# A change to a kernel

A Trainium2 kernel in raw Bass. Each change is traced through the code before it is run; then its result is given, and at the end why.

## The inputs

From the reference program:

~~~python
D_MODEL = 1024
BATCH = 1
SEQ = 1024
DEPTH = 1
HEAD_DIM = 64
FOX_HEADS = 8
FOX_WIDTH = FOX_HEADS * HEAD_DIM
MLSTM_HEADS = 8
MLSTM_QK_DIM = 32
MLSTM_V_DIM = 64
MLSTM_QK_WIDTH = MLSTM_HEADS * MLSTM_QK_DIM
MLSTM_V_WIDTH = MLSTM_HEADS * MLSTM_V_DIM
MIX_WIDTH = FOX_WIDTH + MLSTM_V_WIDTH
CONV_WIDTH = 4
FOX_BLOCK = 128
MLSTM_CHUNK = 64
SPLIT_WIDTHS = (FOX_WIDTH, FOX_WIDTH, FOX_WIDTH, FOX_HEADS,
                MLSTM_QK_WIDTH, MLSTM_QK_WIDTH, MLSTM_V_WIDTH,
                MLSTM_HEADS, MLSTM_HEADS, MLSTM_V_WIDTH)
IN_PROJ_WIDTH = sum(SPLIT_WIDTHS)
N_EXPERTS = 32
TOP_K = 4
D_EXPERT = D_MODEL
SWIGLU_ALPHA = 1.702
SWIGLU_LIMIT = 7.0
MOE_BLOCK = 128
NORM_EPS = 1e-5
kernel_name = "hymba_fox_mlstm_moe_layer"
_drawn_inputs = setup_inputs
def setup_inputs(seed: int = 0) -> dict:
    key = jax.random.key(seed)
    ks = jax.random.split(key, 20)
    n = jax.random.normal
    L = DEPTH
    return {
        "x": n(ks[0], (BATCH, SEQ, D_MODEL), jnp.float32),
        "attn_norm_w": 1.0 + 0.02 * n(ks[1], (L, D_MODEL), jnp.float32),
        "w_in": n(ks[2], (L, D_MODEL, IN_PROJ_WIDTH), jnp.float32) * D_MODEL ** -0.5,
        "fox_f_bias": 3.0 + 0.5 * n(ks[3], (L, FOX_HEADS), jnp.float32),
        "fox_q_norm_w": 1.0 + 0.02 * n(ks[4], (L, HEAD_DIM), jnp.float32),
        "fox_k_norm_w": 1.0 + 0.02 * n(ks[5], (L, HEAD_DIM), jnp.float32),
        "fox_out_norm_w": 1.0 + 0.02 * n(ks[6], (L, FOX_WIDTH), jnp.float32),
        "mlstm_conv_w": 0.5 * n(ks[7], (L, CONV_WIDTH, 2 * MLSTM_QK_WIDTH), jnp.float32),
        "mlstm_i_bias": 0.1 * n(ks[8], (L, MLSTM_HEADS), jnp.float32),
        "mlstm_f_bias": 3.0 + 0.5 * n(ks[9], (L, MLSTM_HEADS), jnp.float32),
        "mlstm_out_norm_w": 1.0 + 0.02 * n(ks[10], (L, MLSTM_V_WIDTH), jnp.float32),
        "w_out": n(ks[11], (L, MIX_WIDTH, D_MODEL), jnp.float32) * MIX_WIDTH ** -0.5,
        "moe_norm_w": 1.0 + 0.02 * n(ks[12], (L, D_MODEL), jnp.float32),
        "router_w": n(ks[13], (L, D_MODEL, N_EXPERTS), jnp.float32) * D_MODEL ** -0.5,
        "router_b": 0.01 * n(ks[14], (L, N_EXPERTS), jnp.float32),
        "expert_w_gate_up": n(ks[15], (L, N_EXPERTS, D_MODEL, 2 * D_EXPERT), jnp.float32) * D_MODEL ** -0.5,
        "expert_b_gate_up": 0.01 * n(ks[16], (L, N_EXPERTS, 2 * D_EXPERT), jnp.float32),
        "expert_w_down": n(ks[17], (L, N_EXPERTS, D_EXPERT, D_MODEL), jnp.float32) * D_EXPERT ** -0.5,
        "expert_b_down": 0.01 * n(ks[18], (L, N_EXPERTS, D_MODEL), jnp.float32),
    }
def setup_inputs(seed=0):
    import zlib
    import numpy as np
    out = dict(_drawn_inputs(seed))
    spreads = {}
    factors = {'mlstm_i_bias': 8.0, 'expert_b_gate_up': 8.0, 'expert_b_down': 8.0}
    for name, (base, spread) in spreads.items():
        noise = np.random.default_rng([zlib.crc32(name.encode()), seed]).standard_normal(out[name].shape)
        drawn = base * np.exp(spread * noise) if base else spread * noise
        out[name] = __import__('jax').numpy.asarray(drawn.astype(out[name].dtype))
    for name, factor in factors.items():
        out[name] = (out[name] * factor).astype(out[name].dtype)
    return out
~~~

## The kernel

This version passes the check below. Parts that the changes do not touch are left out, as marked.

~~~python
from contextlib import ExitStack
import concourse.bass as bass
from concourse import mybir
P = 128
D = 1024
S = 1024
TT = S // P
KT = D // P
H = 8
HD = 64
QK = 32
AUG = HD + 2
VA = HD + 1
NE = 32
TOPK = 4
CH = 512
W_IN = 3096
EPS = 1e-5
ALPHA = 1.702
LIMIT = 7.0
# ... lines 21 to 26 stand in the diff
C_FQ, C_FK, C_FV, C_FF, C_MQ, C_MV, C_MI, C_MF, C_MO = 0, 512, 1024, 1536, 1544, 2056, 2568, 2576, 2584
def layer_kernel(nc, A, out):
    f32, f32r, i32, u32 = mybir.dt.float32, mybir.dt.float32r, mybir.dt.int32, mybir.dt.uint32
    ALU, ACT, AX = mybir.AluOpType, mybir.ActivationFunctionType, mybir.AxisListType
    X = AX.X
    base = (nc.sbuf_base + 63) // 64 * 64
    KB = 1024
    A_X = base
    A_W = A_X + 64 * KB
    A_RAW = A_W + 64 * KB
    A_E = A_RAW + 48 * KB
    class Region:
        def __init__(self, at, size):
            self.at, self.end = at, at + size
        def take(self, name, shape, dt=f32):
            n = 4
            for d in shape[1:]:
                n *= d
            t = nc.alloc_sbuf_tensor_at(name, shape, dt, offset=self.at)
            self.at += (n + 63) // 64 * 64
            assert self.at <= self.end, name
            return t
# ... lines 49 to 54 left out
    RAW = Region(A_RAW, 48 * KB).take("RAW", [P, 3, KT, CH])
    left = nc.sbuf_usable_end - A_E
    ext = Region(A_E, left)
    ident = ext.take("ident", [P, P])
    ones = ext.take("ones", [P, P])
    before = ext.take("before", [P, P])
    causal = ext.take("causal", [P, P])
    causalT = ext.take("causalT", [P, P])
    half = ext.take("half", [P, H])
# ... lines 64 to 69 stand in the diff
    xin = r1.take("xin", [P, 2, D])
    xn = r1.take("xn", [P, 2, D])
    r1b = Region(E0, 16 * KB + 256)
    zg = r1b.take("zg", [P, S])
# ... lines 74 to 76 left out
    SR = 3
# ... lines 78 to 91 left out
    ps = [bank_pairs[i // 2][:, (i % 2) * CH:(i % 2 + 1) * CH] for i in range(8)]
    def pair(i, n):
        return bank_pairs[i][:, 0:n]
    def dram(name, shape, dt=f32):
        return nc.dram_tensor(name, shape, dt, kind="Internal").ap()
    dQ, dK = dram("dQ", [S, H * AUG]), dram("dK", [S, H * AUG])
    dV, dMV, dMO = dram("dV", [S, CH]), dram("dMV", [S, CH]), dram("dMO", [S, CH])
    dQK = dram("dQK", [4 * P, S])
# ... lines 100 to 106 stand in the diff
    w_out = A["w_out"][0].rearrange("(k p) n -> p k n", p=P)
    out2 = out.rearrange("b s d -> (b s) d")
    held = []
    def sem(name):
# ... lines 111 to 125 left out
    def chain(eng, name):
        s, n = sem(name), [0]
        def link(ins):
            n[0] += 1
            ins.then_inc(s, 1)
            eng.wait_ge(s, n[0])
# ... lines 132 to 148 left out
    def stage1():
        s_x = [sem("s1_x0"), sem("s1_x1")]
        s_c, s_zero, s_gw, s_qkw = sem("s1_const"), sem("s1_zero"), sem("s1_gatew"), sem("s1_qkw")
        s_wb = sem("s1_wb")
        s_ss, s_rstd, s_xn, s_tp, s_hi, s_hT = (sem("s1_" + n) for n in ("ss", "rstd", "xn", "tp", "hi", "hT"))
        s_ghi, s_g = sem("s1_ghi"), sem("s1_g")
        s_raw = [sem("s1_raw0"), sem("s1_raw1")]
        s_whi, s_w, s_wused = sem("s1_whi"), sem("s1_w"), sem("s1_wused")
# ... lines 157 to 164 left out
        with nc.Block() as block:
            @block.sync
            def _(sp):
# ... lines 168 to 182 left out
                for u in UNITS:
# ... lines 184 to 188 left out
                    src = stage[:, u % SR].rearrange("p h c -> p (h c)")
# ... lines 190 to 192 left out
                    else:
                        sp.wait_ge(s_staged, u - 2 * TT + 1)
                        to = {"v": dV, "mv": dMV, "mo": dMO}
                        dst = to[kind][tok(j), :] if kind in to else dQK[tok(j // 2), (j % 2) * CH:(j % 2 + 1) * CH]
# ... lines 197 to 237 left out
            def _(act):
                link = chain(act, "s1_act")
                def split_hi(n):
                    act.wait_ge(s_raw[n % 2], 16 * (n // 2 + 1))
                    if n >= 2:
                        act.wait_ge(s_wused, n - 1)
                    act.activation(WH[:, n % 2], RAW[:, n % 2], ACT.Copy).then_inc(s_whi, 1)
# ... lines 245 to 264 left out
                for u in UNITS:
# ... lines 266 to 275 left out
                    else:
                        staged_wait(act, u)
                        fn = ACT.Sigmoid if kind == "mo" else ACT.Copy
                        dst = stage[:, u % SR].rearrange("p h c -> p (h c)")[:, 0:CH]
# ... lines 280 to 284 left out
            def _(dve):
                link = chain(dve, "s1_dve")
                def split_lo(n):
                    dve.wait_ge(s_whi, n + 1)
                    dve.tensor_tensor(WL[:, n % 2], RAW[:, n % 2], WH[:, n % 2].bitcast(f32), ALU.subtract).then_inc(s_w, 1)
# ... lines 290 to 415 left out
    MY = r2r.take("MY", [P, TT, CH])
# ... lines 417 to 435 left out
        s_u, s_cw, s_v, s_w, s_mo = s2("u"), s2("convw"), s2("values"), s2("outw"), [s2("mo0"), s2("mo1")]
        s_qzero, s_qz, s_uz, s_sel, s_vone = s2("qzero"), s2("qz"), s2("uz"), s2("sel"), s2("vone")
        s_cv, s_sg, s_qk, s_kt, s_ktok = s2("conv"), s2("sig"), s2("qkt"), s2("kt"), s2("ktok")
# ... lines 439 to 441 left out
        s_y, s_ysq, s_ysum, s_rs, s_done, s_mow = s2("y"), s2("ysq"), s2("ysum"), s2("rs"), s2("done"), s2("mow")
# ... lines 443 to 498 left out
                def spread(t):
                    if t >= 2:
                        act.wait_ge(s_S, t - 1)
                    for h in range(H):
                        rows = slice(32 * (h % 4), 32 * (h % 4) + 32)
                        last = act.activation(QZ[rows, t % 2, h], QKT[rows, h // 4, tok(t)], ACT.Copy)
                    last.then_inc(s_qz, 1)
# ... lines 506 to 672 left out
    def stage3():
# ... lines 674 to 679 left out
        s_pv, s_o, s_fsq, s_fsum, s_mix, s_hi = s3("pv"), s3("o"), s3("fsq"), s3("fsum"), s3("mix"), s3("hi")
        s_ri, s_zero, s_filled = s3("ri"), s3("zero"), s3("filled")
        with nc.Block() as block:
            @block.sync
            def _(sp):
                for i in range(2 * TT):
                    if i >= 2:
                        sp.wait_ge(s_qkt, i - 1)
                    src = dK if i < TT else dQ
# ... lines 689 to 805 left out
            def _(pe):
# ... lines 807 to 838 left out
                def mixed(t):
                    pe.wait_ge(s_mix, t + 1)
                    free_banks(USER_OF["m", t])
                    for k in range(KT):
                        src = mixf[:, t % 2, k * P:(k + 1) * P] if k < 4 else MY[:, t, (k - 4) * P:(k - 3) * P]
# ... lines 844 to 867 left out
    wb4 = r4.take("wb4", [P, D])
    xr = r4.take("xr", [P, 2, D])
    h2T = r4.take("h2T", [P, KT, P])
    sqr4 = Region(A_RAW, 4 * KB).take("sqr4", [P, D])
# ... lines 872 to 878 stand in the diff
    x1 = r4e.take("x1", [P, 2, D])
    h2 = r4e.take("h2", [P, 2, D])
    rw = r4e.take("rw", [P, KT, NE])
    rb = r4e.take("rb", [P, NE])
    logits = r4e.take("logits", [P, TT, NE])
    def stage4():
        def s4(n):
            return sem("s4_" + n)
        s_raw, s_wb, s_rw, s_x, s_st = [s4("raw0"), s4("raw1")], s4("wb"), s4("rw"), [s4("x0"), s4("x1")], [s4("st0"), s4("st1")]
        s_sh = [s4("sh0"), s4("sh1")]
        s_hi, s_w, s_out, s_x1, s_ss, s_rs, s_h2, s_T, s_h2T, s_l, s_lg = (s4(n) for n in ("hi", "w", "out", "x1d", "ss", "rs", "h2", "T", "h2T", "l", "lg"))
        with nc.Block() as block:
            @block.sync
            def _(sp):
                for c in range(2):
                    sp.dma_start(RAW[:, c], w_out[:, :, c * CH:(c + 1) * CH]).then_inc(s_raw[c], 16)
                sp.dma_start(wb4[:], A["moe_norm_w"][0].partition_broadcast(P)).then_inc(s_wb, 16)
                sp.dma_start(rw[:], A["router_w"][0].rearrange("(k p) e -> p k e", p=P)).then_inc(s_rw, 16)
                sp.dma_start(rb[:], A["router_b"][0].partition_broadcast(P)).then_inc(s_rw, 16)
                for t in range(TT + 1):
                    if t < TT:
                        if t >= 2:
                            sp.wait_ge(s_x1, t - 1)
                        sp.dma_start(xr[:, t % 2], x2[tok(t), :]).then_inc(s_x[t % 2], 16)
                    if t >= 1:
                        sp.wait_ge(s_x1, t)
                        sp.dma_start(dX1[tok(t - 1), :], x1[:, (t - 1) % 2]).then_inc(s_st[(t - 1) % 2], 16)
                        sp.wait_ge(s_h2, t)
                        sp.dma_start(dH2[tok(t - 1), :], h2[:, (t - 1) % 2]).then_inc(s_sh[(t - 1) % 2], 16)
# ... lines 908 to 984 left out
    r5 = Region(A_W, 64 * KB)
    ix8 = r5.take("ix8", [P, TT, 8], u32)
    ixf = r5.take("ixf", [P, TT * TOPK])
    iotaE = r5.take("iotaE", [P, NE])
# ... lines 989 to 992 left out
    rank = r5.take("rank", [P, TT, NE])
    cnt = r5.take("cnt", [P, NE])
    nb = r5.take("nb", [P, NE])
    be = r5.take("be", [P, NE])
# ... lines 997 to 1004 stand in the diff
    g4 = ext.take("g4", [P, TT, TOPK])
    tokid = r5.take("tokid", [P, TT])
    zrow = r5.take("zrow", [P, P])
    tokr = r5.take("tokr", [P, P])
    def stage5():
# ... lines 1010 to 1012 left out
        s_m, s_tab, s_tb, s_tb2, s_ix, s_z = s5("m"), s5("tabs"), s5("tabd"), s5("tabl"), s5("idx"), s5("z")
        with nc.Block() as block:
            @block.sync
            def _(sp):
# ... lines 1017 to 1026 stand in the diff
                sp.wait_ge(s_tb2, 32)
# ... lines 1028 to 1034 stand in the diff
                pool.wait_ge(s_it, 1)
                pool.wait_ge(s_pos, 1)
                pool.wait_ge(s_zd, 16)
                for i in range(TT * TOPK):
                    pool.indirect_dma_start(dTok, bass.IndirectOffsetOnAxis(ap=pos[:, i:i + 1], axis=0),
                                            tokid[:, i // TOPK:i // TOPK + 1], None).then_inc(s_sc, 16)
                pool.wait_ge(s_sc, 16 * TT * TOPK)
# ... lines 1042 to 1046 left out
            def _(dve):
# ... lines 1048 to 1051 left out
                dve.tensor_tensor(g4[:], m8[:, :, 0:TOPK], bc(m8[:, :, 0:1], [P, TT, TOPK]), ALU.subtract).then_inc(s_m, 1)
# ... lines 1053 to 1055 left out
                dve.tensor_reduce(selS[:], sel[:].rearrange("p (t k) e -> p t e k", k=TOPK), X, ALU.add).then_inc(s_sel, 1)
# ... lines 1057 to 1063 left out
                link(dve.tensor_tensor(bs[:], be[:], nb[:], ALU.subtract))
                link(dve.scalar_tensor_tensor(out=rank[:], in0=bc(bs[:].unsqueeze(1), [P, TT, NE]), scalar=float(P), in1=ps[0][:, 0:TT * NE].rearrange("p (t e) -> p t e", e=NE), op0=ALU.mult, op1=ALU.add))
                for k in range(TOPK):
                    last = dve.tensor_tensor(prod[:].rearrange("p (t k) e -> p t k e", k=TOPK)[:, :, k], sel[:].rearrange("p (t k) e -> p t k e", k=TOPK)[:, :, k], rank[:], ALU.mult)
# ... lines 1068 to 1078 stand in the diff
                dve.tensor_tensor(g4[:], g4[:], bc(gsum[:].unsqueeze(2), [P, TT, TOPK]), ALU.mult)
                dve.memset(idxall[:, SBMAX:SBMAX + 1], 0)
                dve.wait_ge(s_tT, 1)
                dve.tensor_copy(idxall[:, 0:SBMAX], ps[2][:, 0:SBMAX]).then_inc(s_ix, 1)
            @block.tensor
            def _(pe):
# ... lines 1085 to 1094 left out
                pe.transpose(ps[2][:, 0:SBMAX], tokr[0:SBMAX], ident[0:SBMAX, 0:SBMAX]).then_inc(s_tT, 1)
    w_gu = A["expert_w_gate_up"][0].rearrange("e (k p) n -> e p k n", p=P)
    w_dn = A["expert_w_down"][0].rearrange("e (k p) n -> e p k n", p=P)
    b_gu, b_dn = A["expert_b_gate_up"][0], A["expert_b_down"][0]
# ... lines 1099 to 1134 stand in the diff
                            dst = RAW[:, c % 3, :, g * HC:(g + 1) * HC]
                            src = w_gu[bass.ds(e, 1), :, :, g * D + c * HC:g * D + (c + 1) * HC]
                        else:
# ... lines 1138 to 1334 stand in the diff
    def stage7():
        def s7(n):
            return sem("s7_" + n)
        s_x, s_k, s_a, s_o = [s7("x0"), s7("x1")], [s7("y0"), s7("y1")], s7("acc"), [s7("out0"), s7("out1")]
        with nc.Block() as block:
            @block.sync
            def _(sp):
                for t in range(TT + 1):
                    if t < TT:
                        if t >= 2:
                            sp.wait_ge(s_o[t % 2], 16 * (t // 2))
                        sp.dma_start(acc[:, t % 2], dX1[tok(t), :]).then_inc(s_x[t % 2], 16)
                    if t >= 1:
                        sp.wait_ge(s_a, TOPK * t)
# ... lines 1349 to 1352 left out
            def _(pool):
                for t in range(TT):
                    if t >= 2:
                        pool.wait_ge(s_a, TOPK * (t - 1))
                    for k in range(TOPK):
                        pool.indirect_dma_start(yk[:, t % 2, k], None, dY, bass.IndirectOffsetOnAxis(ap=pos[:, t * TOPK + k:t * TOPK + k + 1], axis=0)).then_inc(s_k[t % 2], 16)
            @block.vector
            def _(dve):
                for t in range(TT):
                    dve.wait_ge(s_x[t % 2], 16 * (t // 2 + 1))
# ... lines 1363 to 1387 left out
~~~

## The check

Each version is built for the chip and then run in the instruction-level simulator with its race detector on. The run must end, and the outputs must be finite and agree with the reference within bounds. A version can fail by a data race, a semaphore race, a deadlock, NaN or inf, wrong values, a read of memory that it has not written, or a refusal by the build. The simulator fills memory that was never written with NaN and refuses most reads of bytes that still belong to an earlier tile.

## Change 1, to the kernel above

~~~diff
--- before.py
+++ after.py
@@ -21,6 +21,7 @@
 NEG = -1e30
 SBMAX = S * TOPK // P + NE
 SLOTS = SBMAX * P
+SSB = S * TOPK // (2 * P) + NE
 NCH = 6
 GU = 4
 HC = CH // 2
@@ -64,6 +65,7 @@
     onec = ext.take("onec", [P, 1])
     rmsA = ext.take("rmsA", [P, TT])
     rmsB = ext.take("rmsB", [P, TT])
+    A_TR = ext.at
     TR = ext.take("TR", [P, TT, P])
     E0 = ext.at
     r1 = Region(E0, left - (E0 - A_E))
@@ -100,7 +102,7 @@
     dX1, dH2 = dram("dX1", [S, D]), dram("dH2", [S, D])
     dTok = dram("dTok", [SLOTS, 1])
     dY = dram("dY", [SLOTS, D])
-    dTab = dram("dTab", [SBMAX, 1], i32)
+    dTab = dram("dTab", [SSB + 1, 3], i32)
     dN = dram("dN", [1, 1], i32)
     x2 = A["x"].rearrange("b s d -> (b s) d")
     w_in = A["w_in"][0].rearrange("(k p) n -> p k n", p=P)
@@ -872,7 +874,7 @@
     m8 = ext.take("m8", [P, TT, 8])
     pos = ext.take("pos", [P, TT * TOPK], u32)
     idxall = ext.take("idxall", [P, SBMAX + 1], u32)
-    tab = ext.take("tab", [1, SBMAX + 2], i32)
+    tab = ext.take("tab", [1, SSB + 1, 3], i32)
     nblk = ext.take("nblk", [1, 1], i32)
     E1 = ext.at
     r4e = Region(E1, left - (E1 - A_E))
@@ -997,8 +999,11 @@
     bs = r5.take("bs", [P, NE])
     le = r5.take("le", [P, NE])
     srow = r5.take("srow", [P, 1])
-    eidf = r5.take("eidf", [P, 1])
-    eidi = r5.take("eidi", [P, 1], i32)
+    ns = r5.take("ns", [P, NE])
+    se = r5.take("se", [P, NE])
+    hot = r5.take("hot", [P, NE])
+    entf = r5.take("entf", [P, 4])
+    enti = r5.take("enti", [P, 3], i32)
     nbi = r5.take("nbi", [P, 1], i32)
     onesE = r5.take("onesE", [P, NE])
     gsum = r5.take("gsum", [P, TT])
@@ -1017,10 +1022,10 @@
                 sp.wait_ge(s_z, 1)
                 sp.dma_start(dTok.rearrange("(s p) a -> s (p a)", p=P), zrow[0:SBMAX]).then_inc(s_zd, 16)
                 sp.wait_ge(s_tab, 1)
-                sp.dma_start(dTab, eidi[0:SBMAX]).then_inc(s_tb, 16)
+                sp.dma_start(dTab, enti[0:SSB + 1]).then_inc(s_tb, 16)
                 sp.dma_start(dN, nbi[0:1]).then_inc(s_tb, 16)
                 sp.wait_ge(s_tb, 32)
-                sp.dma_start(tab[0:1, 0:SBMAX], dTab.rearrange("s a -> a s")).then_inc(s_tb2, 16)
+                sp.dma_start(tab[0:1].rearrange("a s j -> a (s j)"), dTab.rearrange("(a s) j -> a (s j)", a=1)).then_inc(s_tb2, 16)
                 sp.dma_start(nblk[:], dN).then_inc(s_tb2, 16)
                 sp.wait_ge(s_sc, 16 * TT * TOPK)
                 sp.dma_start(tokr[0:SBMAX], dTok.rearrange("(s p) a -> s (p a)", p=P)).then_inc(s_tk, 16)
@@ -1028,7 +1033,6 @@
             @block.gpsimd
             def _(pool):
                 pool.memset(zrow[:], 0.0).then_inc(s_z, 1)
-                pool.memset(tab[:], 0)
                 pool.iota(iotaE[:], pattern=[[1, NE]], base=0, channel_multiplier=0, allow_small_or_imprecise_dtypes=True)
                 pool.iota(srow[:], pattern=[[1, 1]], base=0, channel_multiplier=1, allow_small_or_imprecise_dtypes=True)
                 pool.iota(tokid[:], pattern=[[P, TT]], base=0, channel_multiplier=1, allow_small_or_imprecise_dtypes=True).then_inc(s_it, 1)
@@ -1068,11 +1072,26 @@
                 link(last)
                 link(dve.tensor_reduce(posf[:], prod[:], X, ALU.add))
                 dve.tensor_copy(pos[:], posf[:]).then_inc(s_pos, 1)
-                link(dve.tensor_scalar(le[:], be[:], srow[:, 0:1], None, ALU.is_le))
-                link(dve.tensor_reduce(eidf[:], le[:], X, ALU.add))
-                link(dve.tensor_scalar(eidf[:], eidf[:], float(NE - 1), None, ALU.min))
-                dve.tensor_copy(eidi[:], eidf[:])
-                dve.tensor_copy(nbi[:], be[:, NE - 1:NE]).then_inc(s_tab, 1)
+                link(dve.tensor_scalar(ns[:], nb[:], 0.0, None, ALU.is_gt))
+                for j in range(2, S // P, 2):
+                    link(dve.scalar_tensor_tensor(out=ns[:], in0=nb[:], scalar=float(j), in1=ns[:], op0=ALU.is_gt, op1=ALU.add))
+                link(dve.tensor_tensor_scan(se[:], onesE[:], ns[:], 0.0, ALU.mult, ALU.add))
+                link(dve.tensor_scalar(le[:], se[:], srow[:, 0:1], None, ALU.is_le))
+                link(dve.tensor_reduce(entf[:, 0:1], le[:], X, ALU.add))
+                link(dve.tensor_scalar(entf[:, 0:1], entf[:, 0:1], float(NE - 1), None, ALU.min))
+                link(dve.tensor_scalar(hot[:], iotaE[:], entf[:, 0:1], None, ALU.is_equal))
+                link(dve.tensor_tensor(ns[:], ns[:], se[:], ALU.subtract))
+                link(dve.scalar_tensor_tensor(out=ns[:], in0=ns[:], scalar=2.0, in1=bs[:], op0=ALU.mult, op1=ALU.add))
+                link(dve.scalar_tensor_tensor(out=ns[:], in0=srow[:, 0:1].broadcast_to([P, NE]), scalar=2.0, in1=ns[:], op0=ALU.mult, op1=ALU.add))
+                link(dve.tensor_tensor(ns[:], ns[:], hot[:], ALU.mult))
+                link(dve.tensor_reduce(entf[:, 1:2], ns[:], X, ALU.add))
+                link(dve.tensor_tensor(hot[:], be[:], hot[:], ALU.mult))
+                link(dve.tensor_reduce(entf[:, 3:4], hot[:], X, ALU.add))
+                link(dve.tensor_tensor(entf[:, 2:3], entf[:, 3:4], entf[:, 1:2], ALU.subtract))
+                link(dve.tensor_scalar(entf[:, 2:3], entf[:, 2:3], 1.5, None, ALU.is_gt))
+                link(dve.tensor_scalar(entf[:, 1:2], entf[:, 1:2], float(SBMAX - 1), None, ALU.min))
+                dve.tensor_copy(enti[:], entf[:, 0:3])
+                dve.tensor_copy(nbi[:], se[:, NE - 1:NE]).then_inc(s_tab, 1)
                 dve.wait_ge(s_e, 1)
                 link(dve.tensor_reduce(gsum[:], g4[:], X, ALU.add))
                 link(dve.reciprocal(gsum[:], gsum[:]))
@@ -1099,36 +1118,54 @@
     r6 = Region(A_X, 128 * KB)
     VH = r6.take("VH", [P, 3, KT, CH], f32r)
     VL = r6.take("VL", [P, 3, KT, CH], f32r)
-    TH = r6.take("TH", [P, KT, P], f32r)
-    TL = r6.take("TL", [P, KT, P], f32r)
-    AH = r6.take("AH", [P, KT, P], f32r)
-    AL = r6.take("AL", [P, KT, P], f32r)
-    gu = r6.take("gu", [P, CH])
-    sg = r6.take("sg", [P, HC])
-    qa = r6.take("qa", [P, 2, HC])
-    ys = r6.take("ys", [P, 2, CH])
+    TH = r6.take("TH", [P, 2, KT, P], f32r)
+    TL = r6.take("TL", [P, 2, KT, P], f32r)
+    AH = r6.take("AH", [P, 2, KT, P], f32r)
+    AL = r6.take("AL", [P, 2, KT, P], f32r)
     r6e = Region(ext.at, nc.sbuf_usable_end - ext.at)
-    brow = r6e.take("brow", [1, 3 * D])
+    gu = r6e.take("gu", [P, 2, CH])
+    r6t = Region(A_TR, 4 * KB)
+    sg = r6t.take("sg", [P, 2, HC])
+    qa = r6t.take("qa", [P, 2, HC])
+    brow = r6e.take("brow", [1, 2, CH])
     bb = r6e.take("bb", [P, 2, CH])
-    xg = r6e.take("xg", [P, D])
-    icur = r6e.take("icur", [P, 1], u32)
+    xg = r6e.take("xg", [P, 2, D])
+    icur = r6e.take("icur", [P, 2], u32)
+    warm = r6e.take("warm", [P, 1])
     HK = KT // 2
+    KP = 1
     def stage6():
         def s6(n):
             return sem("s6_" + n)
         s_raw = [s6(f"raw{i}") for i in range(3)]
         s_hi, s_w = s6("hi"), s6("w")
-        s_mm = s6("mm")
-        s_b, s_bb = s6("bias"), s6("bb")
+        s_wp = s6("wp")
+        s_mm, s_ev = s6("mm"), s6("ev")
+        s_b = [s6("bias0"), s6("bias1")]
+        s_bb = s6("bb")
         s_waited = s6("waited")
-        s_ic, s_xg, s_xT, s_xhi, s_x = s6("ic"), s6("xg"), s6("xT"), s6("xhi"), s6("x")
-        s_gu, s_clip, s_sg, s_q = s6("gu"), s6("clip"), s6("sg"), s6("q")
+        s_ic, s_xg, s_xT, s_xhi, s_x = s6("ic"), [s6("xg0"), s6("xg1")], s6("xT"), s6("xhi"), s6("x")
+        s_g, s_up, s_sg, s_q = s6("g"), s6("up"), s6("sg"), s6("q")
         s_a, s_aT, s_ahi, s_act = s6("a"), s6("aT"), s6("ahi"), s6("act")
-        s_y, s_ys, s_y0 = s6("y"), [s6("ys0"), s6("ys1")], s6("y0")
+        s_st, s_y0, s_warm = [s6("st0"), s6("st1")], s6("y0"), s6("warm")
+        G2, N2 = 2 * GU, 2 * NCH
+        def items(c, nh):
+            return [(h, c * nh + h) for h in range(nh)]
+        def superblocks(eng, body):
+            n = eng.value_load(nblk[0:1, 0:1], min_val=1, max_val=SSB)
+            with eng.Fori(0, SSB) as s:
+                with eng.If(s < n):
+                    two = eng.value_load(tab[0:1, bass.ds(s, 1), 2:3], min_val=0, max_val=1)
+                    with eng.If(two > 0):
+                        body(s, 2)
+                    with eng.Else():
+                        body(s, 1)
+                with eng.Else():
+                    eng.nop()
+            return n
         with nc.Block() as block:
             @block.sync
             def _(sp):
-                n_blocks = sp.value_load(nblk[0:1, 0:1], min_val=1, max_val=SBMAX)
                 def load(c, e):
                     for g in range(2):
                         if c < GU:
@@ -1138,197 +1175,257 @@
                             dst = RAW[:, c % 3, g * HK:(g + 1) * HK]
                             src = w_dn[bass.ds(e, 1), :, g * HK:(g + 1) * HK, (c - GU) * CH:(c - GU + 1) * CH]
                         sp.dma_start(dst, src.rearrange("a p k n -> p (a k) n")).then_inc(s_raw[c % 3], 16)
-                def biases(e):
-                    sp.dma_start(brow[0:1, 0:2 * D], b_gu[bass.ds(e, 1), :]).then_inc(s_b, 16)
-                    sp.dma_start(brow[0:1, 2 * D:3 * D], b_dn[bass.ds(e, 1), :]).then_inc(s_b, 16)
-                e0 = sp.value_load(tab[0:1, 0:1], min_val=0, max_val=NE - 1)
+                def bias(c, e):
+                    if c < GU:
+                        src = b_gu[bass.ds(e, 1), :].rearrange("a (g n) -> a g n", g=2)[:, :, c * HC:(c + 1) * HC]
+                        dst = brow[0:1, c % 2].rearrange("a (g n) -> a g n", g=2)
+                    else:
+                        src, dst = b_dn[bass.ds(e, 1), (c - GU) * CH:(c - GU + 1) * CH], brow[0:1, c % 2]
+                    sp.dma_start(dst, src).then_inc(s_b[c % 2], 16)
+                def body(s, nh):
+                    e = sp.value_load(tab[0:1, bass.ds(s, 1), 0:1], min_val=0, max_val=NE - 1)
+                    en = sp.value_load(tab[0:1, bass.ds(s + 1, 1), 0:1], min_val=0, max_val=NE - 1)
+                    fb = sp.value_load(tab[0:1, bass.ds(s, 1), 1:2], min_val=0, max_val=SBMAX - nh)
+                    for c in range(NCH):
+                        sp.wait_ge(s_bb, s * NCH + (c + 2))
+                        bias((c + 3) % NCH, e if c + 3 < NCH else en)
+                        if c >= GU:
+                            for h, i in items(c, nh):
+                                sp.wait_ge(s_ev, s * N2 + (2 * c + (h + 1) * 2 // nh + 4))
+                                rows = bass.ds(fb * P + h * P, P)
+                                for q in range(2 // nh):
+                                    cols = slice(q * HC, (q + 1) * HC) if nh == 1 else slice(0, CH)
+                                    at = (c - GU) * CH + cols.start
+                                    sp.dma_start(dY[rows, at:at + cols.stop - cols.start], gu[:, i % 2, cols]).then_inc(s_st[i % 2], 16)
+                        sp.wait_ge(s_w, s * N2 + (2 * (c + 3) + 2))
+                        sp.wait_ge(s_wp, s * NCH + (c + 4))
+                        load(c, en)
+                e0 = sp.value_load(tab[0:1, 0, 0:1], min_val=0, max_val=NE - 1)
+                load(0, e0)
+                bias(0, e0)
+                bias(1, e0)
+                load(1, e0)
+                load(2, e0)
+                sp.wait_ge(s_y0, 1)
+                for j in range(2):
+                    sp.dma_start(dY[0:P, j * CH:(j + 1) * CH], gu[:, j]).then_inc(s_st[j], 16)
+                sp.wait_ge(s_bb, 1)
+                bias(2, e0)
                 for c in range(3):
-                    load(c, e0)
-                    if c == 0:
-                        biases(e0)
-                with sp.Fori(0, SBMAX) as s:
-                    with sp.If(s < n_blocks):
-                        e = sp.value_load(tab[0:1, bass.ds(s, 1)], min_val=0, max_val=NE - 1)
-                        en = sp.value_load(tab[0:1, bass.ds(s + 1, 1)], min_val=0, max_val=NE - 1)
-                        for c in range(NCH):
-                            sp.wait_ge(s_w, s * (2 * NCH) + (2 * c + 2))
-                            load((c + 3) % NCH, e if c + 3 < NCH else en)
-                        sp.wait_ge(s_bb, s * NCH + NCH)
-                        biases(en)
-                    with sp.Else():
-                        sp.nop()
+                    sp.wait_ge(s_w, 2 * c + 2)
+                    sp.wait_ge(s_wp, c + 1)
+                    load(c + 3, e0)
+                n = superblocks(sp, body)
                 for i in range(3):
-                    sp.wait_ge(s_raw[i], n_blocks * 64 + 32)
-                sp.wait_ge(s_b, n_blocks * 32 + 32)
-                for j in range(2):
-                    sp.wait_ge(s_ys[j], n_blocks * 16 + 16)
+                    sp.wait_ge(s_raw[i], n * 64 + 64)
+                for i in range(2):
+                    sp.wait_ge(s_b[i], n * 48 + (32 - 16 * i))
+                    sp.wait_ge(s_st[i], n * 32 + 16)
                 sp.sem_inc(s_waited, 1)
             @block.gpsimd
             def _(pool):
                 def wait(s_, value):
                     pool.wait_ge(s_, value)
                     pool.sem_inc(s_waited, 1)
-                n_blocks = pool.value_load(nblk[0:1, 0:1], min_val=1, max_val=SBMAX)
                 def gather():
-                    pool.indirect_dma_start(xg[:], None, dH2, bass.IndirectOffsetOnAxis(ap=icur[:, 0:1], axis=0)).then_inc(s_xg, 16)
-                pool.tensor_copy(icur[:], idxall[:, 0:1]).then_inc(s_ic, 1)
+                    for h in range(2):
+                        pool.indirect_dma_start(xg[:, h], None, dH2, bass.IndirectOffsetOnAxis(ap=icur[:, h:h + 1], axis=0)).then_inc(s_xg[h], 16)
+                def spread(c):
+                    pool.partition_broadcast(bb[:, c % 2], brow[0:1, c % 2], P).then_inc(s_bb, 1)
+                def split_lo(i):
+                    ks = slice(KT - KP, KT)
+                    pool.tensor_tensor(VL[:, i, ks], RAW[:, i, ks], VH[:, i, ks].bitcast(f32), ALU.subtract).then_inc(s_wp, 1)
+                def body(s, nh):
+                    fb = pool.value_load(tab[0:1, bass.ds(s + 1, 1), 1:2], min_val=0, max_val=SBMAX - 1)
+                    for c in range(NCH):
+                        n = c + 1
+                        wait(s_ev, s * N2 + (2 * c + 4))
+                        wait(s_b[n % 2], s * 48 + 16 * (n // 2 + 1))
+                        spread(n)
+                        if c < GU:
+                            for h, i in items(c, nh):
+                                w = 2 // nh
+                                wait(s_ev, s * N2 + (2 * c + (h + 1) * w + 4))
+                                pool.tensor_scalar(gu[:, i % 2, HC:CH], gu[:, i % 2, HC:CH], LIMIT, -LIMIT, ALU.min, ALU.max).then_inc(s_up, w)
+                        wait(s_hi, s * N2 + (2 * (c + 3) + 2))
+                        split_lo(c % 3)
+                        if c == 0:
+                            wait(s_xT, s * 2 + 2)
+                            wait(s_xg[1], s * 16 + 16)
+                            pool.tensor_copy(icur[:], idxall[:, bass.ds(fb, 2)]).then_inc(s_ic, 1)
+                            wait(s_ic, s + 2)
+                            gather()
+                pool.tensor_copy(icur[:], idxall[:, 0:2]).then_inc(s_ic, 1)
                 pool.wait_ge(s_ic, 1)
                 gather()
-                with pool.Fori(0, SBMAX) as s:
-                    with pool.If(s < n_blocks):
-                        wait(s_xT, s + 1)
-                        pool.tensor_copy(icur[:], idxall[:, bass.ds(s + 1, 1)]).then_inc(s_ic, 1)
-                        wait(s_ic, s + 2)
-                        gather()
-                        wait(s_b, s * 32 + 32)
-                        for c in range(NCH):
-                            if c < 2:
-                                wait(s_y, s * 2 + (c + 1))
-                            else:
-                                wait(s_gu, s * GU + (c + 1))
-                            if c < GU:
-                                for g in range(2):
-                                    last = pool.partition_broadcast(bb[:, c % 2, g * HC:(g + 1) * HC], brow[0:1, g * D + c * HC:g * D + (c + 1) * HC], P)
-                            else:
-                                last = pool.partition_broadcast(bb[:, c % 2], brow[0:1, 2 * D + (c - GU) * CH:2 * D + (c - GU + 1) * CH], P)
-                            last.then_inc(s_bb, 1)
-                            if c < GU:
-                                wait(s_gu, s * GU + (c + 3))
-                                pool.tensor_scalar(gu[:, 0:HC], gu[:, 0:HC], LIMIT, -3.0e38, ALU.min, ALU.max)
-                                pool.tensor_scalar(gu[:, HC:CH], gu[:, HC:CH], LIMIT, -LIMIT, ALU.min, ALU.max).then_inc(s_clip, 1)
-                    with pool.Else():
-                        pool.nop()
-                wait(s_xg, n_blocks * 16 + 16)
+                pool.wait_ge(s_b[0], 16)
+                spread(0)
+                for c in range(3):
+                    pool.wait_ge(s_hi, 2 * c + 2)
+                    split_lo(c)
+                n = superblocks(pool, body)
+                wait(s_xg[0], n * 16 + 16)
+                wait(s_xg[1], n * 16 + 16)
             @block.scalar
             def _(act):
-                n_blocks = act.value_load(nblk[0:1, 0:1], min_val=1, max_val=SBMAX)
-                def split_hi(i, arrived):
-                    act.wait_ge(s_raw[i], arrived)
-                    for hf in range(2):
-                        ks = slice(hf * HK, (hf + 1) * HK)
-                        act.activation(VH[:, i, ks], RAW[:, i, ks], ACT.Copy).then_inc(s_hi, 1)
-                def tokens_hi(count):
-                    act.wait_ge(s_xT, count)
-                    act.activation(TH[:].rearrange("p k c -> p (k c)"), pair(3, D), ACT.Copy).then_inc(s_xhi, 1)
-                def act_hi(s, c):
-                    act.wait_ge(s_aT, s * GU + (c + 1))
-                    act.activation(AH[:, 2 * c:2 * c + 2].rearrange("p k c -> p (k c)"), ps[4 + c % 2][:, 0:HC], ACT.Copy).then_inc(s_ahi, 1)
-                act.wait_ge(s_y0, 1)
-                for j in range(2):
-                    act.dma_start(dY[0:P, j * CH:(j + 1) * CH], ys[:, j]).then_inc(s_ys[j], 16)
-                split_hi(0, 32)
-                split_hi(1, 32)
-                tokens_hi(1)
-                with act.Fori(0, SBMAX) as s:
-                    with act.If(s < n_blocks):
-                        for c in range(NCH):
-                            n2 = c + 2
-                            act.wait_ge(s_mm, s * NCH + (c + 1))
-                            split_hi(n2 % 3, s * 64 + 32 * (n2 // 3 + 1))
-                            if 1 <= c <= GU:
-                                act_hi(s, c - 1)
+                def split_hi(i, hf):
+                    ks = slice(hf * HK, (hf + 1) * HK)
+                    act.activation(VH[:, i, ks], RAW[:, i, ks], ACT.Copy).then_inc(s_hi, 1)
+                def tokens_hi(h):
+                    act.activation(TH[:, h].rearrange("p k c -> p (k c)"), pair(3, D), ACT.Copy).then_inc(s_xhi, 1)
+                def act_hi(s, i, nh):
+                    c, h, w = i // nh, i % nh, 2 // nh
+                    act.wait_ge(s_aT, s * G2 + (i + 1) * w)
+                    act.activation(AH[:, h, 2 * c:2 * c + 2].rearrange("p k c -> p (k c)"), ps[4 + i % 2][:, 0:HC], ACT.Copy).then_inc(s_ahi, w)
+                def body(s, nh):
+                    w = 2 // nh
+                    act.wait_ge(s_warm, s + 1)
+                    act.activation(warm[:], onec[:], ACT.Sigmoid).then_inc(s_warm, 1)
+                    if nh == 2:
+                        act.wait_ge(s_xT, s * 2 + 2)
+                        tokens_hi(1)
+                    else:
+                        act.sem_inc(s_xhi, 1)
+                    for c in range(NCH):
+                        for h, i in items(c, nh):
+                            if c == GU and h == 0:
+                                act_hi(s, i - 1, nh)
+                                act.wait_ge(s_xT, s * 2 + 3)
+                                tokens_hi(0)
+                            if h == nh - 1:
+                                act.wait_ge(s_mm, s * N2 + (2 * c + 2))
+                                act.wait_ge(s_raw[c % 3], s * 64 + 32 * ((c + 3) // 3 + 1))
+                                split_hi(c % 3, 0)
+                            if 1 <= i < GU * nh:
+                                act_hi(s, i - 1, nh)
                             if c < GU:
-                                act.wait_ge(s_clip, s * GU + (c + 1))
-                                act.wait_ge(s_a, s * GU + (c + 1))
-                                act.activation(sg[:], gu[:, 0:HC], ACT.Sigmoid, scale=ALPHA).then_inc(s_sg, 1)
-                                if c == GU - 1:
-                                    tokens_hi(s + 2)
-                            else:
-                                j = c - GU
-                                act.wait_ge(s_y, s * 2 + (j + 3))
-                                act.dma_start(dY[bass.ds(s * P, P), j * CH:(j + 1) * CH], ys[:, j]).then_inc(s_ys[j], 16)
-                    with act.Else():
-                        act.nop()
+                                act.wait_ge(s_g, s * G2 + (i + 1) * w)
+                                act.activation(sg[:, i % 2], gu[:, i % 2, 0:HC], ACT.Sigmoid, scale=ALPHA).then_inc(s_sg, w)
+                            if h == nh - 1:
+                                split_hi(c % 3, 1)
+                for c in range(3):
+                    act.wait_ge(s_raw[c], 32)
+                    split_hi(c, 0)
+                    split_hi(c, 1)
+                    if c == 0:
+                        act.wait_ge(s_xT, 1)
+                        tokens_hi(0)
+                act.activation(warm[:], onec[:], ACT.Copy).then_inc(s_warm, 1)
+                superblocks(act, body)
             @block.vector
             def _(dve):
-                n_blocks = dve.value_load(nblk[0:1, 0:1], min_val=1, max_val=SBMAX)
-                def split_lo(i, rounded):
-                    for hf in range(2):
-                        dve.wait_ge(s_hi, rounded + hf)
-                        ks = slice(hf * HK, (hf + 1) * HK)
-                        dve.tensor_tensor(VL[:, i, ks], RAW[:, i, ks], VH[:, i, ks].bitcast(f32), ALU.subtract).then_inc(s_w, 1)
-                def tokens_lo(count):
+                def split_lo(i, hf, rounded):
+                    dve.wait_ge(s_hi, rounded)
+                    ks = slice(hf * HK, (hf + 1) * HK - (KP if hf else 0))
+                    dve.tensor_tensor(VL[:, i, ks], RAW[:, i, ks], VH[:, i, ks].bitcast(f32), ALU.subtract).then_inc(s_w, 1)
+                def tokens_lo(h, count):
                     dve.wait_ge(s_xhi, count)
-                    dve.tensor_tensor(TL[:].rearrange("p k c -> p (k c)"), pair(3, D), TH[:].rearrange("p k c -> p (k c)").bitcast(f32), ALU.subtract).then_inc(s_x, 1)
-                def act_lo(s, c):
-                    dve.wait_ge(s_ahi, s * GU + (c + 1))
-                    dve.tensor_tensor(AL[:, 2 * c:2 * c + 2].rearrange("p k c -> p (k c)"), ps[4 + c % 2][:, 0:HC],
-                                      AH[:, 2 * c:2 * c + 2].rearrange("p k c -> p (k c)").bitcast(f32), ALU.subtract).then_inc(s_act, 1)
-                dve.memset(ys[:], 0.0).then_inc(s_y0, 1)
-                dve.sem_inc(s_a, 1)
-                dve.sem_inc(s_gu, 2)
+                    dve.tensor_tensor(TL[:, h].rearrange("p k c -> p (k c)"), pair(3, D), TH[:, h].rearrange("p k c -> p (k c)").bitcast(f32), ALU.subtract).then_inc(s_x, 1)
+                def act_lo(s, i, nh):
+                    c, h, w = i // nh, i % nh, 2 // nh
+                    dve.wait_ge(s_ahi, s * G2 + (i + 1) * w)
+                    dve.tensor_tensor(AL[:, h, 2 * c:2 * c + 2].rearrange("p k c -> p (k c)"), ps[4 + i % 2][:, 0:HC],
+                                      AH[:, h, 2 * c:2 * c + 2].rearrange("p k c -> p (k c)").bitcast(f32), ALU.subtract).then_inc(s_act, w)
+                def body(s, nh):
+                    w = 2 // nh
+                    if nh == 2:
+                        tokens_lo(1, s * 2 + 2)
+                    else:
+                        dve.wait_ge(s_xhi, s * 2 + 2)
+                        dve.sem_inc(s_x, 1)
+                    for c in range(NCH):
+                        for h, i in items(c, nh):
+                            b = i % 2
+                            if c == GU and h == 0:
+                                act_lo(s, i - 1, nh)
+                                tokens_lo(0, s * 2 + 3)
+                            dve.wait_ge(s_a, s * G2 + (2 + min(G2, max(0, i - 1) * w)))
+                            if i < 2:
+                                dve.wait_ge(s_st[b], s * 32 + 16)
+                            elif i - 2 >= GU * nh:
+                                dve.wait_ge(s_st[b], s * 32 + 32)
+                            dve.wait_ge(s_mm, s * N2 + (i + 1) * w)
+                            dve.wait_ge(s_bb, s * NCH + (c + 1))
+                            dve.tensor_tensor(gu[:, b], ps[2 * (c % 2) + h], bb[:, c % 2], ALU.add).then_inc(s_ev, w)
+                            if c < GU:
+                                dve.wait_ge(s_ev, s * N2 + ((i + 1) * w + 4))
+                                dve.tensor_scalar(gu[:, b, 0:HC], gu[:, b, 0:HC], LIMIT, None, ALU.min).then_inc(s_g, w)
+                            if h == nh - 1:
+                                split_lo(c % 3, 0, s * N2 + (2 * (c + 3) + 1))
+                            if 1 <= i < GU * nh:
+                                act_lo(s, i - 1, nh)
+                            if c < GU:
+                                dve.wait_ge(s_sg, s * G2 + (i + 1) * w)
+                                dve.tensor_tensor(sg[:, b], gu[:, b, 0:HC], sg[:, b], ALU.mult).then_inc(s_q, w)
+                                dve.wait_ge(s_q, s * G2 + (i + 1) * w)
+                                dve.wait_ge(s_up, s * G2 + (i + 1) * w)
+                                dve.scalar_tensor_tensor(out=qa[:, b], in0=gu[:, b, HC:CH], scalar=1.0, in1=sg[:, b], op0=ALU.add, op1=ALU.mult).then_inc(s_a, w)
+                            if h == nh - 1:
+                                split_lo(c % 3, 1, s * N2 + (2 * (c + 3) + 2))
+                dve.memset(gu[:], 0.0).then_inc(s_y0, 1)
+                dve.sem_inc(s_a, 2)
+                dve.sem_inc(s_ev, 4)
                 dve.sem_inc(s_act, 2)
-                dve.sem_inc(s_y, 2)
-                split_lo(0, 1)
-                split_lo(1, 3)
-                tokens_lo(1)
-                with dve.Fori(0, SBMAX) as s:
-                    with dve.If(s < n_blocks):
-                        for c in range(NCH):
-                            split_lo((c + 2) % 3, s * (2 * NCH) + (2 * (c + 2) + 1))
-                            if c == GU:
-                                act_lo(s, c - 1)
-                            dve.wait_ge(s_mm, s * NCH + (c + 2))
-                            dve.wait_ge(s_bb, s * NCH + (c + 1))
-                            if c < GU:
-                                dve.wait_ge(s_a, s * GU + (c + 1))
-                                dve.tensor_tensor(gu[:], ps[c % 2], bb[:, c % 2], ALU.add).then_inc(s_gu, 1)
-                                if c >= 1:
-                                    act_lo(s, c - 1)
-                                dve.wait_ge(s_clip, s * GU + (c + 1))
-                                dve.wait_ge(s_sg, s * GU + (c + 1))
-                                dve.tensor_tensor(sg[:], gu[:, 0:HC], sg[:], ALU.mult).then_inc(s_q, 1)
-                                dve.wait_ge(s_q, s * GU + (c + 1))
-                                dve.scalar_tensor_tensor(out=qa[:, c % 2], in0=gu[:, HC:CH], scalar=1.0, in1=sg[:], op0=ALU.add, op1=ALU.mult).then_inc(s_a, 1)
-                                if c == GU - 1:
-                                    tokens_lo(s + 2)
-                            else:
-                                j = c - GU
-                                dve.wait_ge(s_ys[j], s * 16 + 16)
-                                dve.tensor_tensor(ys[:, j], ps[2 + j], bb[:, c % 2], ALU.add).then_inc(s_y, 1)
-                    with dve.Else():
-                        dve.nop()
+                for c in range(3):
+                    split_lo(c, 0, 2 * c + 1)
+                    split_lo(c, 1, 2 * c + 2)
+                    if c == 0:
+                        tokens_lo(0, 1)
+                superblocks(dve, body)
             @block.tensor
             def _(pe):
-                n_blocks = pe.value_load(nblk[0:1, 0:1], min_val=1, max_val=SBMAX)
-                def tokens(count):
-                    pe.wait_ge(s_xg, count * 16)
+                def tokens(h, arrived, taken=None):
+                    pe.wait_ge(s_xg[h], arrived)
+                    if taken is not None:
+                        pe.wait_ge(s_x, taken)
                     for k in range(KT):
-                        last = pe.transpose(ps[6 + k // 4][:, (k % 4) * P:(k % 4 + 1) * P], xg[:, k * P:(k + 1) * P], ident[:])
+                        last = pe.transpose(ps[6 + k // 4][:, (k % 4) * P:(k % 4 + 1) * P], xg[:, h, k * P:(k + 1) * P], ident[:])
                     last.then_inc(s_xT, 1)
                 def product(s, o, c, lh, ll, ks):
                     for k in ks:
                         if k % HK == 0:
-                            pe.wait_ge(s_w, s * (2 * NCH) + (2 * c + 1 + k // HK))
+                            pe.wait_ge(s_w, s * N2 + (2 * c + 1 + k // HK))
+                        if k == KT - KP:
+                            pe.wait_ge(s_wp, s * NCH + (c + 1))
                         last = mm3(pe, o, lh[:, k], ll[:, k], VH[:, c % 3, k], VL[:, c % 3, k], k == 0, k == KT - 1)
                     return last
-                def turned(s, c):
-                    pe.wait_ge(s_a, s * GU + (c + 2))
-                    pe.wait_ge(s_act, s * GU + (c + 1))
-                    for i in range(2):
-                        last = pe.transpose(ps[4 + c % 2][:, i * P:(i + 1) * P], qa[:, c % 2, i * P:(i + 1) * P], ident[:])
-                    last.then_inc(s_aT, 1)
-                pe.sem_inc(s_mm, 1)
-                tokens(1)
-                with pe.Fori(0, SBMAX) as s:
-                    with pe.If(s < n_blocks):
-                        pe.wait_ge(s_x, s + 1)
-                        for c in range(GU):
-                            pe.wait_ge(s_gu, s * GU + (c + 1))
-                            product(s, ps[c % 2], c, TH, TL, range(KT)).then_inc(s_mm, 1)
-                            if c >= 1:
-                                turned(s, c - 1)
-                        tokens(s + 2)
-                        pe.wait_ge(s_y, s * 2 + 1)
-                        pe.wait_ge(s_act, s * GU + (GU + 1))
-                        product(s, ps[2], GU, AH, AL, range(KT - 2))
-                        turned(s, GU - 1)
-                        pe.wait_ge(s_act, s * GU + (GU + 2))
-                        product(s, ps[2], GU, AH, AL, range(KT - 2, KT)).then_inc(s_mm, 1)
-                        pe.wait_ge(s_y, s * 2 + 2)
-                        product(s, ps[3], GU + 1, AH, AL, range(KT)).then_inc(s_mm, 1)
-                    with pe.Else():
-                        pe.nop()
+                def turned(s, i, nh):
+                    w = 2 // nh
+                    pe.wait_ge(s_a, s * G2 + (2 + (i + 1) * w))
+                    pe.wait_ge(s_act, s * G2 + (2 + max(0, i - 1) * w))
+                    for j in range(2):
+                        last = pe.transpose(ps[4 + i % 2][:, j * P:(j + 1) * P], qa[:, i % 2, j * P:(j + 1) * P], ident[:])
+                    last.then_inc(s_aT, w)
+                def body(s, nh):
+                    w = 2 // nh
+                    if nh == 2:
+                        tokens(1, s * 16 + 16, s * 2 + 1)
+                    else:
+                        pe.wait_ge(s_x, s * 2 + 1)
+                        pe.sem_inc(s_xT, 1)
+                    for c in range(NCH):
+                        if c == GU:
+                            tokens(0, s * 16 + 32, s * 2 + 2)
+                        pe.wait_ge(s_ev, s * N2 + (2 * c + 2))
+                        for h, i in items(c, nh):
+                            o = ps[2 * (c % 2) + h]
+                            if c == 0:
+                                pe.wait_ge(s_x, s * 2 + (h + 1))
+                            if c < GU:
+                                product(s, o, c, TH[:, h], TL[:, h], range(KT)).then_inc(s_mm, w)
+                                if i >= 1:
+                                    turned(s, i - 1, nh)
+                            elif i == GU * nh:
+                                pe.wait_ge(s_act, s * G2 + (2 + ((GU - 2) * nh + 1) * w))
+                                product(s, o, c, AH[:, h], AL[:, h], range(KT - 2))
+                                turned(s, i - 1, nh)
+                                pe.wait_ge(s_act, s * G2 + (2 + ((GU - 1) * nh + 1) * w))
+                                product(s, o, c, AH[:, h], AL[:, h], range(KT - 2, KT)).then_inc(s_mm, w)
+                            else:
+                                pe.wait_ge(s_act, s * G2 + (2 + G2))
+                                product(s, o, c, AH[:, h], AL[:, h], range(KT)).then_inc(s_mm, w)
+                tokens(0, 16)
+                superblocks(pe, body)
     r7 = Region(A_X, 128 * KB)
     yk = r7.take("yk", [P, 2, TOPK, D])
     acc = r7.take("acc", [P, 2, D])
~~~

### Trace

1. Hunks in order.
 - SSB = 4096/256 + 32 = 48.
 - A_TR marks TR's address. dTab becomes [49,3] and tab [1,49,3].
 - r5 gains ns, se, hot, entf and enti.
 - Stage 5's table DMAs change, the memset of tab goes, and DVE builds (expert, first block, two).
 - Stage 6: TH/TL/AH/AL double; gu, sg and xg get two slots; brow shrinks to two rows. sg and qa lie on TR. A loop over superblocks with nh = 1 or 2 replaces the block loop. Semaphores wp, ev, b[2], xg[2], g, up, st[2] and warm are new.

2. Is there space? r6: VH and VL take 48 KB each and the four token/activation tiles 8 KB each, so 128 KB exactly. sg and qa take 2048 + 2048 = 4096 bytes, all of TR. The visible ext takes: 2560 + 256 + 4096 + m8 256 + pos 128 + idxall 320 + tab 640 + nblk 64 + g4 128 = 8448 bytes. r6e: gu 4096, brow 4096, bb 4096, xg 8192, icur 64, warm 64 = 20608, sum 29056. The Trainium skill's SBUF page leaves about 208 KiB, so about 32768 bytes after 176 KB. It fits, growing by 384 bytes.

3. Is the table right? nb is at most 8. `is_gt` 0, 2, 4, 6 gives 1,1,2,2,3,3,4,4 for nb = 1..8. ns − se = −start; doubled plus bs plus 2·srow gives bs + 2(s − start). be − fb > 1.5 marks a pair: nb = 3 gives remainders 3 and 1, so 1 then 0. Entries past the end clamp to e = 31 and fb ≤ 63. `idxall[:, bass.ds(fb, 2)]` ends at column 64, written by the memset of column SBMAX. Every step is linked before its reader. `enti[0:SSB + 1]` fills 49 × 3 and tab receives all 147 words, so the removed memset leaves nothing unwritten.

4. Weights. The prologue loads chunks 0..2, splits them and loads 3..5, so s_w = 6, s_wp = 3, raw = 64. Body c: s_w reaches 12s + 2(c+3) + 2 and s_wp 6s + c + 4, exactly SP's waits before `load(c, en)`. ACT at c = 0 waits raw[0] 64, at c = 3 waits 96, filled by SP's load at c = 0. The end is 64n + 64. VH slot c%3 is rewritten only after `s_mm` 12s + 2c + 2. The last k slice's VL comes from Pool and PE waits s_wp 6s + c + 1 before it. Closed.

5. Biases. b0 gets chunks 0, 2, 4, 6: for n = 6 Pool waits 48s + 64, which is the fourth. b1 for n = 1 waits 16. Reuse of brow for c+3 waits s_bb 6s + c + 2, the broadcast of c+1. bb slot (c+1)%2 is overwritten after s_ev 12s + 2c + 4, when chunk c−1 has left. Ends: 48n + 32 and 48n + 16. They match.

6. gu slots. Start s_ev = 4; item i brings it to 12s + 4 + (i+1)w. DVE waits s_a for item i−2 before reuse, and that item's s_a follows both s_sg and s_up. Stores: prologue 16 each; nh = 2 stores each slot at items 8,10 and 9,11; nh = 1 stores two halves at items 4 and 5. Each adds 32. Items 10 and 11 wait 32s + 32, items 0 and 1 wait 32s + 16. The zero store to dY rows 0..127 is waited by DVE before s_ev lets SP write them again.

7. PSUM. Products use bank 2(c%2)+h; PE waits s_ev 12s + 2c + 2, so chunk c−2 is out. Transposes use banks 4 and 5 after `act_lo` of item t−2. For i = 4nh, k 0..5 needs item 2nh, count 2nh+1, and k 6..7 needs item 3nh; both waits say so. Banks 6,7: tokens(1) waits s_x 2s + 1 and tokens(0) waits 2s + 2. TH[:,0] is rewritten after s_xT 2s + 3, behind the products. qa[b] is rewritten after `act_lo(i−1)`, whose s_aT follows turned(i−2). Closed.

8. Does any cycle exist? Item i: PE multiplies i, turns i−1 (needs s_a of i−1); ACT rounds half a chunk, then act_hi(i−1), then sigmoid i; DVE evacuates i, clips, split, act_lo(i−1), waits sigmoid, s_up. Pool's clip of i waits s_ev of i. Pool's split waits ACT's second half, issued after its sigmoid. Its later gather waits s_xT 2s + 2, posted at PE's body start. At i = 4nh turned(i−1) sits inside the product and both ACT and DVE take it first. SP's store waits s_ev of chunk 4 after loads 0..3 for the next superblock were issued. No cycle appears in either branch.

9. Gather: icur is overwritten after s_xT 2s + 2 and xg[1] 16s + 16; xg[0] has landed since PE read it. For nh = 1 xg[1] is fetched and unused, and the wait still covers it. Good.

10. Do the plain increments in the nh = 1 branch keep order? PE's `sem_inc(s_xT, 1)` follows s_x 2s + 1, which implies the previous transpose. ACT's `sem_inc(s_xhi, 1)` and DVE's `sem_inc(s_x, 1)` follow tokens_hi(0) and tokens_lo(0) of the previous body with no wait on those. The Trainium skill's PSUM page warns that a sequencer-only increment is not a completion signal of earlier engine work. Between them lie two chunks of further work in the same strict FIFO, but not a wait naming that completion. If `sem_inc` counts as sequencer-only in the detector, PE's wait s_x 2s + 1 could be met by the wrong increment. The printed lines do not settle how it is modelled; this stays possible, not certain.

11. `then_inc(s_ev, w)` with w = 2 raises a compute semaphore by two. The Trainium skill's overview gives compute increments as 1; whether the builder refuses 2 is not shown. Residual risk.

12. New operands: Pool's tensor_scalar and tensor_tensor touch SBUF only. DVE's products have at most one PSUM input. Dynamic indices stay at s+1 ≤ 48 and rows end at 8192.

13. Weighing: counts, banks, slots and bounds agree in both branches. The riskiest new access is the double use of gu as clip buffer and output stage, closed by `dve.wait_ge(s_st[b], s * 32 + 16)` and the s_a wait. The increments in step 10, then step 11, remain the main doubts. The forecast is a pass.

Verdict before the run: it passes the check (chance of passing: 66 in 100).

### Result

The version failed with a semaphore race.

~~~text
SemaphoreRace: Activation (I-8074) increments semaphore 116:s6_xhi from 5 to 6 and is not ordered after DVE (I-8405)'s wait for it >= 5, which can be met by Activation (I-8056) (incremented it to 5) and also by this update: on hardware the wait may pass after either.
~~~

## Trying a fix

Step 10 named this: Activation's plain `act.sem_inc(s_xhi, 1)`, 5 to 6 at s = 2, may overtake its own `tokens_hi(0)`, counted by DVE's wait for 5. The repair must order it behind that increment; waiting for s_xT at 2s + 2 also covers DVE's plain s_x increment.

~~~diff
--- before.py
+++ after.py
@@ -1286,4 +1286,5 @@
                         tokens_hi(1)
                     else:
+                        act.wait_ge(s_xT, s * 2 + 2)
                         act.sem_inc(s_xhi, 1)
                     for c in range(NCH):
~~~

PE raises s_xT to 2s + 2 after s_x 2s + 1, which DVE's `tokens_lo(0)` posts after its s_xhi wait. Both plain increments then follow the waits they could have met. No cycle arises: PE's post needs only the previous body's work, and the nh = 2 branch already has this wait. No count or space changes. The remaining risk is a later fault, in values or in a branch not yet reached. Chance of passing: 84 in 100.

The patched version passed the check.

The run confirms that the wait before `act.sem_inc(s_xhi, 1)` suffices for this check; the patched version was not run on a chip. It cures the fault and gives up only ACT's freedom to run ahead of PE's body start when nh = 1. The forecast's "follow the waits they could have met" is too strong: PE repeats its wait for `s_x` 2s + 1 after posting `s_xT`. DVE's plain increment is safe there, being ordered after the increments which that wait counts.

## Why change 1 failed

The rule, from the message and the detector's ordering: an increment that a `wait_ge` did not count, but that could also meet it, must be ordered after that wait, or after the increments that the wait did count.

Before the change `s_xhi` rose only by the activation in `tokens_hi`, behind a wait on `s_xT`. The nh = 2 branch keeps that form. The else branch has neither the activation nor the wait.

ACT's other waits do not replace it. In superblock 1, `s_mm` 24 needs `s_ev` 24 and `s_act` 18, both posted by DVE before `tokens_lo(0)`. `s_raw` stems from earlier loads, and the `s_warm` count that superblock 2 awaits comes from before `tokens_hi(0)`.

Harm on a chip is unclear. If 5 is posted before 6, DVE is merely late. The Trainium skill's PSUM page says that a sequencer-only increment may fire while engine work is in flight, which could release DVE before TH is written. No run shows whether `sem_inc` can overtake that far.

The trace in hindsight. Step 10 reached the right line and the right doubt, that a plain increment does not follow earlier engine work, but left it at "The printed lines do not settle how it is modelled". It carried the doubt through to PE's wait for `s_x` only. It did not ask whether the increment of `s_xhi` to 2s + 2 was ordered after DVE's wait for 2s + 1. Comparing the two branches would have shown this: only nh = 2 has `act.wait_ge(s_xT, s * 2 + 2)`.

In the failing version DVE's `dve.wait_ge(s_xhi, s * 2 + 2)` does not show that PE has passed its wait for `s_x` 2s + 1, so `dve.sem_inc(s_x, 1)` is likely a second race of the same kind. The added wait orders that pair too, since ACT then waits on PE.

Step 11's doubt about increments of 2 has no weight for this check: the patched version keeps `then_inc(s_ev, w)` and passes. The forecast of a pass gave too little weight to a doubt that a comparison of the branches could settle.

To carry over. When one branch replaces an engine instruction with a bare `sem_inc` to keep counts equal, compare its waits with the other branch's. Then check that the bare increment is ordered after each wait that does not count it, or after the increments that this wait counted.
